# A change to a kernel

A Trainium2 kernel in raw Bass. Each change is traced through the code before it is run; then its result is given, and at the end why.

## The inputs

From the reference program:

~~~python
D_MODEL = 1024
BATCH = 1
SEQ = 128
DEPTH = 2
DEC_BATCH = 1
DEC_SEQ = 256
PAST_LEN = 128
GRID_W = 64
N_MIXERS = 2
N_HEADS = 16
N_KV_HEADS = 4
HEAD_DIM = D_MODEL // N_HEADS
Q_PER_KV = N_HEADS // N_KV_HEADS
ROPE_THETA = 10000.0
Q_BLOCK = 128
POOL_WINDOWS = (2, 4, 8, 16)
N_POOL_GROUPS = len(POOL_WINDOWS)
POOL_GROUP_DIM = D_MODEL // N_POOL_GROUPS
N_EXPERT_GROUPS = 4
EXPERTS_PER_GROUP = 8
N_EXPERTS = N_EXPERT_GROUPS * EXPERTS_PER_GROUP
TOP_K_IN_GROUP = 2
D_EXPERT = D_MODEL // 4
N_ATTN_LAYERS = (DEPTH + N_MIXERS - 1) // N_MIXERS
N_POOL_LAYERS = DEPTH // N_MIXERS
N_MOD = 6
EPS = 1e-6
kernel_name = "hybrid_diffusion_gqa_pool_hmoe_step"
F32 = jnp.float32
_drawn_inputs = setup_inputs
def setup_inputs(seed: int = 0) -> dict:
    key = jax.random.key(seed)
    ks = jax.random.split(key, 24)
    def nrm(k, shape, s):
        return jax.random.normal(k, shape, F32) * s
    dq = (N_HEADS + 2 * N_KV_HEADS) * HEAD_DIM
    return {
        "x_prompt": nrm(ks[0], (BATCH, SEQ, D_MODEL), 1.0),
        "x_sample": nrm(ks[1], (DEC_BATCH, DEC_SEQ, D_MODEL), 1.0),
        "c": nrm(ks[2], (DEC_BATCH, D_MODEL), 1.0),
        "cache_k": nrm(ks[3], (DEC_BATCH, N_ATTN_LAYERS, PAST_LEN, N_KV_HEADS, HEAD_DIM), 1.0),
        "cache_v": nrm(ks[4], (DEC_BATCH, N_ATTN_LAYERS, PAST_LEN, N_KV_HEADS, HEAD_DIM), 1.0),
        "c_ctx": nrm(ks[5], (D_MODEL,), 1.0),
        "norm_mix_g": 1.0 + nrm(ks[6], (DEPTH, D_MODEL), 0.02),
        "norm_ffn_g": 1.0 + nrm(ks[7], (DEPTH, D_MODEL), 0.02),
        "ada_w": nrm(ks[8], (DEPTH, D_MODEL, N_MOD * D_MODEL), D_MODEL ** -0.5),
        "ada_b": nrm(ks[9], (DEPTH, N_MOD * D_MODEL), 0.02),
        "attn_w_qkv": nrm(ks[10], (N_ATTN_LAYERS, D_MODEL, dq), D_MODEL ** -0.5),
        "attn_q_norm": 1.0 + nrm(ks[11], (N_ATTN_LAYERS, HEAD_DIM), 0.02),
        "attn_k_norm": 1.0 + nrm(ks[12], (N_ATTN_LAYERS, HEAD_DIM), 0.02),
        "attn_w_o": nrm(ks[13], (N_ATTN_LAYERS, N_HEADS * HEAD_DIM, D_MODEL), (N_HEADS * HEAD_DIM) ** -0.5),
        "pool_w": nrm(ks[14], (N_POOL_LAYERS, N_POOL_GROUPS, POOL_GROUP_DIM, POOL_GROUP_DIM), POOL_GROUP_DIM ** -0.5),
        "pool_scale": 1.0 + nrm(ks[15], (N_POOL_LAYERS, D_MODEL), 0.1),
        "moe_w_group": nrm(ks[16], (DEPTH, D_MODEL, N_EXPERT_GROUPS), D_MODEL ** -0.5),
        "moe_w_expert": nrm(ks[17], (DEPTH, N_EXPERT_GROUPS, D_MODEL, EXPERTS_PER_GROUP), D_MODEL ** -0.5),
        "moe_w_gate": nrm(ks[18], (DEPTH, N_EXPERTS, D_MODEL, D_EXPERT), D_MODEL ** -0.5),
        "moe_w_up": nrm(ks[19], (DEPTH, N_EXPERTS, D_MODEL, D_EXPERT), D_MODEL ** -0.5),
        "moe_w_down": nrm(ks[20], (DEPTH, N_EXPERTS, D_EXPERT, D_MODEL), D_EXPERT ** -0.5),
    }
def setup_inputs(seed=0):
    import zlib
    import numpy as np
    out = dict(_drawn_inputs(seed))
    spreads = {}
    factors = {'attn_q_norm': 3.36}
    for name, (base, spread) in spreads.items():
        noise = np.random.default_rng([zlib.crc32(name.encode()), seed]).standard_normal(out[name].shape)
        drawn = base * np.exp(spread * noise) if base else spread * noise
        out[name] = __import__('jax').numpy.asarray(drawn.astype(out[name].dtype))
    for name, factor in factors.items():
        out[name] = (out[name] * factor).astype(out[name].dtype)
    return out
~~~

## The kernel

This version passes the check below. Parts that the changes do not touch are left out, as marked.

~~~python
from contextlib import ExitStack
import numpy as np
import concourse.bass as bass
from concourse import mybir
F32 = mybir.dt.float32
U32 = mybir.dt.uint32
ALU = mybir.AluOpType
ACT = mybir.ActivationFunctionType
AX = mybir.AxisListType
P = 128
D = 1024
KD = D // P
NTOK = 384
TT = NTOK // P
CTX = 128
# ... lines 16 to 18 left out
KEYS = 512
NE, NG, EPG = 32, 4, 8
FE = 256
# ... lines 22 to 26 left out
RING = 4
SLOTS = RING + 2
# ... lines 29 to 60 left out
    put("tiles", np.arange(NT)[None, :] * TC)
# ... lines 62 to 76 left out
    tiles = [[], [], []]
# ... lines 78 to 95 left out
def build(nc, x_prompt, x_sample, c, cache_k, cache_v, c_ctx, norm_mix_g, norm_ffn_g, ada_w, ada_b,
# ... lines 97 to 99 left out
    with ExitStack() as ctx:
        def sb(name, shape, dt=F32):
            return ctx.enter_context(nc.sbuf_tensor(name, shape, dt))
        def sem(name):
            return ctx.enter_context(nc.semaphore(name))
        ring = sb("ring", [P, RING, 3 * KD * FE])
        adaw = sb("adaw", [P, 2, KD, ACH])
        xT = sb("xT", [P, KD, NTOK])
        hT = sb("hT", [P, KD, NTOK])
# ... lines 109 to 122 left out
        ss = sb("ss", [P, 64])
# ... lines 124 to 146 left out
        probs = low[:, o:o + 4 * 2 * NTOK].rearrange("p (u j t) -> p u j t", u=4, j=2)
        high = ring[:, 2:4, :].rearrange("p a b -> p (a b)")
        wo = high[:, 0:KD * D].rearrange("p (k n) -> p k n", k=KD)
# ... lines 150 to 165 left out
        sq = free[:, 0:KD * NTOK].rearrange("p (k n) -> p k n", k=KD)
        sums = free[:, 3200:3200 + NTOK]
        rows_out = free[:, 0:TT * D].rearrange("p (t d) -> p t d", t=TT)
        bands = free[:, 0:NBAND]
        BAND_AT = {1: (0, SPAN), 2: (4 * SPAN, SPAN), 0: (8 * SPAN, CTX)}
# ... lines 171 to 178 left out
        diff = cc[:, 0:KD * NTOK].rearrange("p (k t) -> p k t", k=KD)
        poolw = hT[:, :, :].rearrange("p k t -> p (k t)")[:, 0:2 * D].rearrange("p (g k n) -> p g k n", g=4, k=2)
        flat_h = hT[:, :, :].rearrange("p k t -> p (k t)")
# ... lines 182 to 187 left out
        IN_X = KD * NTOK // (2 * FE)
        sixth_gu = [xT[:, :, :].rearrange("p k t -> p (k t)"), adas[:, 2:4, :].rearrange("p a n -> p (a n)")]
# ... lines 190 to 192 left out
        bank = [ctx.enter_context(nc.psum_tensor(f"bank{i}", [P, 512], F32)) for i in range(3)]
        pairs = [ctx.enter_context(nc.psum_tensor(f"bank{i}", [P, 2, 512], F32)) for i in (3, 5)]
        bank += [pair[:, i, :] for pair in pairs for i in range(2)]
# ... lines 196 to 202 left out
        ada_mm, ada_copied, ada_vec, mods_ready = map(sem, ("ada_mm", "ada_copied", "ada_vec", "mods_ready"))
# ... lines 204 to 209 left out
        sc_mm, sc_max, sc_exp, sc_normed = map(sem, ("sc_mm", "sc_max", "sc_exp", "sc_normed"))
        pt_mm, pt_copied, pt3_mm, pt3_copied, pv_mm, o_copied = map(sem, (
            "pt_mm", "pt_copied", "pt3_mm", "pt3_copied", "pv_mm", "o_copied"))
        side_mm, side_copied = sem("side_mm"), sem("side_copied")
        mix_mm = {n: sem(f"mix_mm{n}") for n in (0, 2)}
        x_new = {n: sem(f"x_new{n}") for n in (0, 2)}
# ... lines 216 to 224 left out
        s_win = [sem(f"s_win{b}") for b in range(SLOTS)]
        s_wout = [sem(f"s_wout{b}") for b in range(SLOTS)]
        s_last_half = sem("s_last_half")
        WIN_DMAS = [16] * RING + [16, 32]
        WOUT_DMAS = [16] * RING + [32, 16]
# ... lines 230 to 249 left out
            "xg_mm", "xgT_ready", "gu_mm", "silu_ready", "hid_ready", "hid_mm", "hidT_ready", "down_mm", "y_ready"))
        s_xin = [[sem(f"s_xin{t}{k}") for k in range(2)] for t in range(TT)]
        std_t = sem("std_t")
# ... lines 253 to 259 stand in the diff
        SIDE = {7: ("q", 0), 8: ("q", 1), 11: ("k", 0)}
        SIDE.update({4 * n + 6: ("o", n) for n in range(NU // 4)})
        SIDE_STEPS = sorted(SIDE)
# ... lines 263 to 269 stand in the diff
        PT_BANK, PT3_BANK = 1, 7
        POOL_ORDER = tuple(range(KD))
        POOL_BANKS = (6, 7, 3, 4, 5, 6, 7, 3)
        DIFF_BANKS = (3, 4, 5, 6, 7, 3, 4, 5)
# ... lines 274 to 279 stand in the diff
        @block.sync
        def _(sp):
            def load_ada(i):
                if ADA_PRIOR[i] >= 0:
                    sp.wait_ge(ada_mm, ADA_PRIOR[i] + 1)
                sp.dma_start(ada_place[ADA_AT[i]], ada_w[i // NCH, i % NCH]).then_inc(s_adaw[ADA_SIGNAL[i]], 16)
            def load_in(l, e, b, arrived):
                w = moe_w_in[l, bass.ds(e, 1)].rearrange("o p n -> (o p) n")
                if b < RING:
                    sp.dma_start(ring[:, b, 0:2 * KD * FE], w).then_inc(arrived, 16)
                elif b == RING:
                    sp.dma_start(more_gu, w).then_inc(arrived, 16)
                else:
                    sp.dma_start(sixth_gu[0], w[:, 0:IN_X * 2 * FE]).then_inc(arrived, 16)
                    sp.dma_start(sixth_gu[1], w[:, IN_X * 2 * FE:KD * 2 * FE]).then_inc(arrived, 16)
            def load_out(l, e, b, arrived):
                w = moe_w_out[l, bass.ds(e, 1)].rearrange("o p n -> (o p) n")
                if b < RING:
                    sp.dma_start(ring[:, b, 2 * KD * FE:], w).then_inc(arrived, 16)
                elif b == RING:
                    for j in range(2):
                        sp.dma_start(more_down[j], w[:, j * D:(j + 1) * D]).then_inc(arrived, 16)
                else:
                    sp.dma_start(sixth_down, w).then_inc(arrived, 16)
            def load_expert(l, b):
                load_in(l, b, b, s_win[b])
                load_out(l, b, b, s_wout[b])
# ... lines 307 to 319 left out
            sp.wait_ge(ada_mm, 5)
            sp.dma_start(wo.rearrange("p k n -> p (k n)"), attn_w_o).then_inc(s_wo, 16)
            for i in range(8, 2 * NCH - 3):
# ... lines 323 to 339 stand in the diff
                        load_expert(l, b)
                    sp.wait_ge(x_sum, TT)
                    load_in(l, RING, RING, s_win[RING])
                sp.wait_ge(hb_mm, l * 6 + 6)
                load_out(l, RING, RING, s_wout[RING])
                if l == 0:
                    sp.wait_ge(s_rowsout, 48)
                    sp.dma_start(bands, bands_in).then_inc(s_bands, 16)
                    sp.wait_ge(ada_vec, 3)
                sp.wait_ge(x1_mm, l * 6 + 6)
                sp.wait_ge(xg_mm, l * NE + 1)
                load_in(l, RING + 1, RING + 1, s_win[RING + 1])
                load_out(l, RING + 1, RING + 1, s_wout[RING + 1])
                def refill_in(s, b):
                    sp.wait_ge(gu_mm, s + (l * NE + 1 - SLOTS))
                    load_in(l, s, b, s_win[b])
                def refill_out(s, b):
                    sp.wait_ge(down_mm, s + (l * NE + 1 - SLOTS))
                    load_out(l, s, b, s_wout[b])
# ... lines 359 to 371 left out
                for half, arrived in enumerate((s_win[b], s_last_half)):
                    columns = slice(half * KD * FE, (half + 1) * KD * FE)
                    sp.dma_start(ring[:, b, columns], moe_w_in[l, NE - 1, :, columns]).then_inc(arrived, 16)
                refill_out(NE - 2, (NE - 2) % SLOTS)
                refill_out(NE - 1, b)
                def load_extra(j):
# ... lines 378 to 380 left out
                    load_in(l, e, EXTRA_SLOT, xs_w[l])
                    load_out(l, e, EXTRA_SLOT, xs_w[l])
# ... lines 383 to 400 left out
        def _(pool):
# ... lines 402 to 414 left out
            row_limit, res_limit = pool.to_reg(2 * NTOK - 1), pool.to_reg(4 * NTOK - 1)
            for l in range(2):
                if l == 0:
                    pool.wait_ge(ada_mm, 21)
# ... lines 419 to 487 left out
        def _(act):
            A = nc.scalar
# ... lines 490 to 497 left out
            for i in range(2):
                A.activation(condT[:, :, 30 + i], gains[:, 40 + 8 * i:48 + 8 * i], ACT.Silu).then_inc(cond_ready, 1)
            act.wait_ge(s_const, 16)
            for n, t in enumerate(QTILES):
# ... lines 502 to 505 left out
                A.activation(free[:, t * D:(t + 1) * D], xtok[:, t, :], ACT.Square,
                             accum_out=ss[:, t:t + 1]).then_inc(ss_ready, 1)
                act.wait_ge(ss_ready, n + 1)
                A.activation(ss[:, 4 + t:5 + t], ss[:, t:t + 1], ACT.Sqrt, scale=1.0 / D, bias=C("eps")).then_inc(std_x, 1)
            def set_copy(n):
                act.wait_ge(ada_mm, SETS[n + 1])
                A.activation(adas[:, n, :], bank[SET_BANK[n]][:, :], ACT.Copy).then_inc(ada_copied, 1)
            for n in range(6):
                act.wait_ge(xt_mm, n + 1)
                t, q = n // 2, n % 2
                A.activation(xT[:, 4 * q:4 * q + 4, t * P:(t + 1) * P],
                             bank[4 + n % 2][:, :].rearrange("p (k t) -> p k t", k=4), ACT.Copy).then_inc(xt_copied, 1)
            set_copy(0)
            for g in range(9):
# ... lines 520 to 522 left out
                A.activation(qkv[:, t, n * 512:(n + 1) * 512], b[:, :], ACT.Copy).then_inc(qkv_copied, 1)
# ... lines 524 to 528 left out
                A.activation(tmp[0][:, n * 512:n * 512 + w], b[:, 0:w], ACT.Square).then_inc(qkv_sq, 1)
                if g == 8:
                    n_k = 0
                    for (kind, kt, _), b in zip(TURNED, TURNED_BANKS):
                        if kind == "k":
# ... lines 534 to 536 left out
                            for (parity, kv) in ((0, 0), (1, 0), (0, 1), (1, 1)):
                                last = A.activation(kT[64 * parity:64 * parity + 64, kv::2, (kt + 1) * P:(kt + 2) * P],
                                                    four[64 * kv:64 * kv + 64], ACT.Copy)
                            last.then_inc(k_copied, 1)
                if g == 6:
                    set_copy(1)
                if n == 2:
                    act.wait_ge(qk_ms, g // 3 + 1)
                    A.activation(ss[:, 40:60], ss[:, 20:40], ACT.Sqrt).then_inc(qk_std, 1)
            sides = 0
            for u in range(STEPS):
                if u < NU:
                    t, kv, i = UNITS[u]
                    nk = P if t == 0 else 3 * P
                    act.wait_ge(sc_max, u + 1)
                    if u >= 4:
                        act.wait_ge(pt_mm, u - 3)
# ... lines 554 to 565 stand in the diff
                    act.wait_ge(pt3_mm, v + 1)
                    if v >= 4:
                        act.wait_ge(pv_mm, v // 4)
                    A.activation(probsT[:, kv % 2, 2, 256 * i:256 * i + 256], bank[PT3_BANK][:, 0:256], ACT.Copy)\
# ... lines 570 to 574 left out
                if u in SIDE:
                    job = SIDE[u]
                    four = bank[0][:, :].rearrange("p (k t) -> p k t", k=4)
                    if job[0] == "o":
                        t, c2 = UNITS[4 * job[1]][0], job[1] % 2
                        act.wait_ge(pv_mm, job[1] + 1)
                        A.activation(hT[:, 4 * c2:4 * c2 + 4, t * P:(t + 1) * P], four, ACT.Copy).then_inc(o_copied, 1)
                    else:
                        sides += 1
                        act.wait_ge(side_mm, sides)
                        if job[0] == "q":
                            A.activation(qT[:, 4 * job[1]:4 * job[1] + 4, 0:P], four, ACT.Copy).then_inc(side_copied, 1)
                        else:
                            for (parity, kv) in ((0, 0), (1, 0), (0, 1), (1, 1)):
                                last = A.activation(kT[64 * parity:64 * parity + 64, kv::2, 0:P],
                                                    four[64 * kv:64 * kv + 64, 0:2], ACT.Copy)
                            last.then_inc(side_copied, 1)
            def norm_act(n):
# ... lines 593 to 595 left out
                for i in range(KD):
                    k = POOL_ORDER[i] if n == 2 else i
                    act.wait_ge(x_new[n], (KD + k + 1, 0, 2 * (i + 1))[n])
                    A.activation(sq[:, i], xT[:, k, :], ACT.Square).then_inc(sq_ready, 1)
                act.wait_ge(st_mm, m * 3 + 1)
                A.activation(sums, bank[STAT_BANKS[m]][:, 0:NTOK], ACT.Copy).then_inc(std_ready, 1)
                act.wait_ge(st_mm, m * 3 + 2)
                A.activation(ss[:, 8:11], bank[STAT_BANKS[m]][:, NTOK:NTOK + TT], ACT.Sqrt, scale=1.0 / (32 * D), bias=C("eps"))\
                    .then_inc(std_ready, 1)
            def modulate_act(n, l, scale, shift, place):
                for k in range(KD):
                    act.wait_ge(xr_ready, n // 2 * KD + k + 1)
                    A.activation(place(k), hT[:, k, CTX:NTOK], ACT.Identity, bias=mod(l, shift, k, 1),
                                 scale=mod(l, scale, k, 1)).then_inc(h_new, 1)
            for l in range(2):
                if l:
                    A.activation(ss[:, 7:8], C("eps"), ACT.Sqrt)
                    def square(n):
                        t = TILES_BACK[n]
                        act.wait_ge(x_sum, n + 1)
                        A.activation(junk, xtok[:, t, :], ACT.Square, accum_out=ss[:, t:t + 1]).then_inc(ss_ready, 1)
                        act.wait_ge(ss_ready, TT + n + 1)
                        A.activation(ss[:, 4 + t:5 + t], ss[:, t:t + 1], ACT.Sqrt, scale=1.0 / D, bias=C("eps"))\
                            .then_inc(std_t, 1)
                    def raw(n):
                        t, q = TILES_BACK[n // 2], n % 2
                        act.wait_ge(xt_mm, 6 + n + 1)
                        A.activation(xT[:, 4 * q:4 * q + 4, t * P:(t + 1) * P],
# ... lines 624 to 632 left out
                    for k in range(0, KD, 2):
                        act.wait_ge(df_mm, k + 1)
                        for cond, a, b in CONDS:
                            last = A.activation(diff[:, k, a:b], bank[DIFF_BANKS[k]][:, a:b], ACT.Identity,
                                                bias=constant[:, k, cond:cond + 1], scale=mod(1, 1, k, cond))
# ... lines 638 to 641 left out
                modulate_act(2 * l, l, 4, 3, lambda k: hT[:, k, CTX:NTOK])
                act.wait_ge(lgT_mm, l + 1)
                A.activation(rt[0:NG + NE, 160:160 + NTOK], bank[7][0:NG + NE, 0:NTOK], ACT.Copy).then_inc(lgT_copied, 1)
                if l == 0:
                    act.wait_ge(s_out, 32)
                for n in range(6):
                    t, q = n // 2, n % 2
                    act.wait_ge(hb_mm, l * 6 + n + 1)
                    A.activation(rows_out[:, t, :].rearrange("p (k q) -> p q k", k=KD)[:, 64 * q:64 * q + 64, :],
# ... lines 651 to 656 left out
                A.activation(rt[:, 112:124], rt[:, 112:124], ACT.Exp).then_inc(gexp, 1)
                act.wait_ge(apart, l + 1)
                A.activation(rt[:, 136:139], rt[:, 136:139], ACT.Exp).then_inc(texp, 1)
                def keep(n):
# ... lines 661 to 666 stand in the diff
                    act.wait_ge(gu_mm, l * NE + s + 1)
                    if old:
                        act.wait_ge(hid_ready, l * NE + s - 1)
                    A.activation(gated[:, p], bank[p][:, 0:P], ACT.Silu).then_inc(silu_ready, 1)
                silu(0, 0, old=False)
                for s in range(1, RING + 2):
                    silu(s, s % 2, old=s > 1)
                loops = (NE - RING - 2) // 2
                with act.Fori(0, loops) as r:
                    for b in range(2):
                        silu(r * 2 + (RING + 2 + b), b)
                act.wait_ge(x_down[l], 1)
                n_extra = act.value_load(extra_e[0:1, EXTRA:EXTRA + 1], min_val=0, max_val=EXTRA)
                def extra(j):
                    act.wait_ge(x_products[l], j * 3 + 2)
                    A.activation(gated[:, 0], bank[0][:, 0:P], ACT.Silu).then_inc(x_silu[l], 1)
                extra_tiles(act, n_extra, extra)
                act.wait_ge(results_in, l + 1)
                for t in TILES_BACK if l == 0 else range(TT):
                    act.dma_start(parts[t][:, 1], res_dram[l][NTOK + t * P:NTOK + (t + 1) * P, :]).then_inc(s_xin[t][1], 16)
                if l == 0:
                    set_copy(3)
# ... lines 689 to 693 left out
        def _(dve):
# ... lines 695 to 698 left out
            def scale_x(n):
                t = QTILES[n]
                dve.wait_ge(std_x, n + 1)
                order(V.reciprocal(ss[:, 12 + t:13 + t], ss[:, 4 + t:5 + t]))
                V.tensor_scalar(dg[:, t], ident, ss[:, 12 + t:13 + t], None, ALU.mult).then_inc(dgx_ready, 1)
            def turned(n):
                dve.wait_ge(hn_mm, n + 1)
                t, q = QTILES[n // 2], n % 2
                V.tensor_copy(hT[:, 4 * q:4 * q + 4, t * P:(t + 1) * P],
# ... lines 708 to 730 left out
            dve.wait_ge(ada_vec, 1)
            modulation(0, 0, 0, 2)
            scales(0, 1, 0)
            V.memset(ss[:, 15:16], 0.0).then_inc(mods_ready, 1)
            dve.wait_ge(hn_copied, 6)
            for cond, a, b in reversed(CONDS):
                for k in range(KD):
                    V.tensor_scalar(hT[:, k, a:b], hT[:, k, a:b], mod(0, 1, k, cond), mod(0, 0, k, cond),
# ... lines 739 to 742 left out
            def qk_stats(g):
                dve.wait_ge(qkv_sq, 3 * g + 3)
                V.tensor_reduce(ss[:, 20:40], tmp[0].rearrange("p (h d) -> p h d", d=HD), AX.X, ALU.add)\
                    .then_inc(qk_summed, 1)
                dve.wait_ge(qk_summed, g + 1)
                V.tensor_scalar(ss[:, 20:40], ss[:, 20:40], 1.0 / HD, EPS, ALU.mult, ALU.add).then_inc(qk_ms, 1)
            def qk_norm(g):
                t = QTILES[g]
                dve.wait_ge(qk_std, g + 1)
                order(V.reciprocal(ss[:, 20:40], ss[:, 40:60]))
                qk = qkv[:, t, 0:NORMED].rearrange("p (h d) -> p h d", d=HD)
                dve.wait_ge(qkv_copied, 3 * g + 3)
                order(V.tensor_tensor(qk, qk, ss[:, 20:40].unsqueeze(2).to_broadcast([P, 20, HD]), ALU.mult))
# ... lines 756 to 783 left out
            for u in range(STEPS):
                if u < NU:
                    nk = P if UNITS[u][0] == 0 else 3 * P
# ... lines 787 to 793 stand in the diff
                    nk = P if UNITS[v][0] == 0 else 3 * P
                    dve.wait_ge(sc_exp, v + 1)
                    order(V.reciprocal(rt[:, 64 + 2 * (v % 4):66 + 2 * (v % 4)], rt[:, 2 * v:2 * v + 2]))
                    for j in range(2):
                        c = 64 + 2 * (v % 4) + j
                        last = V.tensor_scalar(probs[:, v % 4, j, 0:nk], probs[:, v % 4, j, 0:nk], rt[:, c:c + 1], None,
                                               ALU.mult)
                    last.then_inc(sc_normed, 1)
                if 2 <= u < NU + 2:
                    v = u - 2
                    t, kv, i = UNITS[v]
# ... lines 805 to 812 left out
                if u == MODS_STEP:
                    dve.wait_ge(ada_vec, 2)
                    modulation(1, 0, 2, 5)
                    scales(0, 4, 16)
                    V.memset(ss[:, 16:17], 0.0).then_inc(mods_ready, 1)
                if u in WO_STEPS:
                    d = WO_STEPS[u]
                    dve.wait_ge(mix_mm[0], d + 1)
                    V.scalar_tensor_tensor(xT[:, d, CTX:NTOK], bank[WO_BANKS[d % 2]][:, 0:NTOK - CTX], mod(0, 2, d, 1),
                                           xT[:, d, CTX:NTOK], ALU.mult, ALU.add).then_inc(x_new[0], 1)
            for d in range(KD):
                dve.wait_ge(mix_mm[0], KD + d + 1)
                V.scalar_tensor_tensor(xT[:, d, 0:CTX], bank[3 + d % 2][:, 0:CTX], mod(0, 2, d, 0),
                                       xT[:, d, 0:CTX], ALU.mult, ALU.add).then_inc(x_new[0], 1)
            def add_pooled():
                for i, k in enumerate(POOL_ORDER):
                    dve.wait_ge(mix_mm[2], i + 1)
                    for cond, a, b in CONDS:
                        V.scalar_tensor_tensor(xT[:, k, a:b], bank[POOL_BANKS[i]][:, a:b], mod(1, 2, k, cond),
                                               xT[:, k, a:b], ALU.mult, ALU.add).then_inc(x_new[2], 1)
            def norm_dve(n, l, scale, shift, place):
                m = n // 2
                dve.wait_ge(std_ready, m * 2 + 2)
                order(V.reciprocal(ss[:, 12:15], ss[:, 8:11]))
                V.tensor_tensor(dg[:, :, :], ident.unsqueeze(1).to_broadcast([P, TT, P]),
                                ss[:, 12:15].unsqueeze(2).to_broadcast([P, TT, P]), ALU.mult).then_inc(root_ready, 1)
                rstd = bank[STAT_BANKS[m]][:, 0:NTOK]
                dve.wait_ge(st_mm, m * 3 + 3)
                V.tensor_tensor(hT[:, 0, :], xT[:, 0, :], rstd, ALU.mult).then_inc(xr_ready, 1)
                for k in range(KD):
                    if k + 1 < KD:
                        V.tensor_tensor(hT[:, k + 1, :], xT[:, k + 1, :], rstd, ALU.mult).then_inc(xr_ready, 1)
                    dve.wait_ge(xr_ready, m * KD + k + 1)
                    V.tensor_scalar(place(k), hT[:, k, 0:CTX], mod(l, scale, k, 0), mod(l, shift, k, 0),
                                    ALU.mult, ALU.add).then_inc(h_ctx, 1)
            def pick(values, mark, rev, best, n):
                shape = [P, TT, n]
                order(V.tensor_reduce(best, values, AX.X, ALU.max))
                order(V.tensor_tensor(mark, values, best.unsqueeze(2).to_broadcast(shape), ALU.is_equal))
                order(V.tensor_tensor(mark, mark, rev.unsqueeze(1).to_broadcast(shape), ALU.mult))
                order(V.tensor_reduce(rt[:, 108:111], mark, AX.X, ALU.max))
                order(V.tensor_tensor(mark, mark, rt[:, 108:111].unsqueeze(2).to_broadcast(shape), ALU.is_equal))
            def router(l):
# ... lines 856 to 875 left out
                over, full = rt[0:NE, 152:153], rt[0:NE, 48:48 + NTOK // TC - 1]
                order(V.tensor_tensor(full, bank[6][0:NE, 128:129].to_broadcast([NE, NTOK // TC - 1]),
                                      C("full")[0:NE], ALU.is_gt))
                V.tensor_reduce(over, full, AX.X, ALU.add).then_inc(over_ready, 1)
# ... lines 880 to 890 left out
                for k, mark in enumerate((first, second)):
                    order(V.tensor_tensor(mark, mark, work, ALU.mult))
                    order(V.tensor_reduce(rt[:, 36 + 3 * k:39 + 3 * k], mark, AX.X, ALU.add))
# ... lines 894 to 896 left out
                                      C("tiles").unsqueeze(1).to_broadcast(by_tile), ALU.is_ge))
                order(V.tensor_reduce(tile_at, in_tile, AX.X, ALU.add))
                order(V.tensor_scalar(tile_at, tile_at, float(TC), -float(TC), ALU.mult, ALU.add))
                order(V.tensor_tensor(place_at, rt[:, 36:42], tile_at, ALU.subtract))
                V.tensor_tensor(in_tile, C("tiles").unsqueeze(1).to_broadcast(by_tile),
                                tile_at.unsqueeze(2).to_broadcast(by_tile), ALU.is_equal)
# ... lines 903 to 907 left out
                order(V.tensor_reduce(gbest, ge.rearrange("p (t g) -> p t g", t=TT), AX.X, ALU.add))
# ... lines 909 to 915 left out
                order(V.tensor_scalar(at, name, NTOK - NONE, -float(NTOK), ALU.is_ge, ALU.mult))
# ... lines 917 to 921 left out
                order(V.tensor_scalar(wm[:, :, 1], at, CTX - NONE, None, ALU.is_lt))
# ... lines 923 to 927 left out
                order(V.tensor_reduce(rt[0:1, 80:80 + EXTRA], count, AX.X, ALU.add))
# ... lines 929 to 933 left out
            def experts(l):
# ... lines 935 to 987 left out
                def extra(j):
# ... lines 989 to 1004 left out
                    dve.wait_ge(x_down[l], j + 2)
                    V.scalar_tensor_tensor(yout[:, 0], bank[4][:, :], wcur[:, 0, 0:1], yout[:, 0], ALU.mult, ALU.mult)\
# ... lines 1007 to 1017 stand in the diff
                dve.wait_ge(std_t, n + 1)
                order(V.reciprocal(ss[:, 12 + t:13 + t], ss[:, 4 + t:5 + t]))
# ... lines 1020 to 1022 left out
                V.tensor_scalar(part, part, ss[:, 12 + t:13 + t], None, ALU.mult).then_inc(band_ready, 1)
# ... lines 1024 to 1034 left out
            V.memset(ss[:, 18:19], 0.0).then_inc(mods_ready, 1)
# ... lines 1036 to 1043 left out
            dve.wait_ge(ada_vec, 4)
            vectors_of(3, 1, 4 * KD + KD // 2, 6 * KD)
            scales(1, 4, 24)
            V.memset(ss[:, 16:17], 0.0).then_inc(mods_ready, 1)
            scale_tile(2)
            for k in range(1, KD, 2):
                dve.wait_ge(df_mm, k + 1)
                for cond, a, b in CONDS:
                    last = V.tensor_scalar(diff[:, k, a:b], bank[DIFF_BANKS[k]][:, a:b], mod(1, 1, k, cond),
# ... lines 1053 to 1056 left out
            norm_dve(2, 1, 4, 3, lambda k: hT[:, k, 0:CTX])
            router(1)
# ... lines 1059 to 1063 left out
        def _(pe):
# ... lines 1065 to 1068 left out
            def ada(i):
                n = set_of(i)
                c = 30 - 2 * (i - SETS[n])
                if i == 0:
                    pe.wait_ge(cond_ready, 2)
                pe.wait_ge(s_adaw[ADA_SIGNAL[i]], 16 * ADA_USE[i])
                out = bank[SET_BANK[n]]
                w = ada_place[ADA_AT[i]].rearrange("p (k n) -> p k n", k=KD)
                for half in range(2):
                    for j in range(4):
                        k = 4 * half + j
                        last = T.matmul(out[32 * j:32 * j + 32, :], condT[:, k, c:c + 32], w[:, k],
                                        start=i == SETS[n] and half == 0, stop=i + 1 == SETS[n + 1] and half == 1,
                                        skip_group_check=True)
                last.then_inc(ada_mm, 1)
            def vectors(n):
                pe.wait_ge(ada_copied, n + 1)
                a, b = SETS[n], SETS[n + 1]
                out = bank[VECTOR_BANK[n]][:, 8 * a:8 * b].rearrange("p (c j x) -> p j c x", j=4, x=2)
                for j in range(4):
                    last = T.matmul(out[:, j], adas[:, n, j * P:(j + 1) * P],
                                    C("sel")[:, 0:2 * (b - a)].rearrange("p (c x) -> p c x", x=2), start=True, stop=True)
                last.then_inc(ada_vec, 1)
# ... lines 1092 to 1112 left out
            for i in range(4):
                ada(i)
# ... lines 1115 to 1117 left out
            vectors(0)
# ... lines 1119 to 1135 left out
            for g in range(9):
# ... lines 1137 to 1140 left out
                for k in range(KD):
# ... lines 1142 to 1145 left out
                    last = T.matmul(bank[5 + g % 3][:, :], hT[:, k, t * P:(t + 1) * P], wqkv[n][:, k, :],
# ... lines 1147 to 1153 left out
                if g in AFTER_QKV:
                    ada(AFTER_QKV[g])
# ... lines 1156 to 1158 left out
            vectors(1)
            ada(10)
            pe.wait_ge(qk_copied, 4)
            pe.wait_ge(k_copied, 3)
            def side_free(u):
# ... lines 1164 to 1168 left out
                if job[0] == "o":
                    pe.wait_ge(o_copied, job[1] + 1)
# ... lines 1171 to 1173 left out
            for u in range(STEPS):
                if u < NU:
                    t, kv, i = UNITS[u]
                    keys = slice(0, P) if t == 0 else slice(P, KEYS)
                    if u >= 2:
                        pe.wait_ge(sc_exp, u - 1)
# ... lines 1180 to 1186 stand in the diff
                if u in ADA_STEPS:
                    ada(ADA_STEPS[u])
                if u in SIDE and SIDE[u][0] == "o":
                    n = SIDE[u][1]
                    t, kv, _ = UNITS[4 * n]
                    side_free(u)
                    pe.wait_ge(pt_copied, 4 * n + 4)
                    if t:
                        pe.wait_ge(pt3_copied, 4 * n + 4)
                    nb = 1 if t == 0 else 3
                    for k in range(nb):
                        for a in range(2):
# ... lines 1199 to 1204 left out
                if 2 <= u < NU + 2:
                    v = u - 2
                    t = UNITS[v][0]
# ... lines 1208 to 1210 left out
                    for k in range(1 if t == 0 else 2):
                        for j in range(2):
                            last = T.transpose(bank[PT_BANK][:, (2 * k + j) * P:(2 * k + j + 1) * P],
                                               probs[:, v % 4, j, k * P:(k + 1) * P], ident)
                    last.then_inc(pt_mm, 1)
                    if t:
                        if v:
                            pe.wait_ge(pt3_copied, v)
                        for j in range(2):
                            last = T.transpose(bank[PT3_BANK][:, j * P:(j + 1) * P], probs[:, v % 4, j, 2 * P:3 * P], ident)
# ... lines 1221 to 1230 left out
                if u in WO_STEPS:
                    d = WO_STEPS[u]
                    if d == 0:
# ... lines 1234 to 1241 stand in the diff
                        last = T.matmul(bank[WO_BANKS[d % 2]][:, 0:NTOK - CTX], wo[:, k, d * P:(d + 1) * P], hT[:, k, CTX:NTOK],
                                        start=k == 0, stop=k == KD - 1)
# ... lines 1244 to 1249 stand in the diff
                    last = T.matmul(bank[3 + d % 2][:, 0:CTX], wo[:, k, d * P:(d + 1) * P], hT[:, k, 0:CTX],
                                    start=k == 0, stop=k == KD - 1)
                last.then_inc(mix_mm[0], 1)
            def busy(n):
                for _ in range(n):
                    T.matmul(bank[0][:, 0:P], ident, ident, start=True, stop=True)
            def norm_pe(n):
                if n == 2:
                    pe.wait_ge(x_new[2], 8)
                m = n // 2
                stat = bank[STAT_BANKS[m]]
                for k in range(KD):
                    pe.wait_ge(sq_ready, m * KD + k + 1)
                    j = 32 * (k % 4)
                    last = T.matmul(stat[j:j + 32, 0:NTOK], ones[:, 0:32], sq[:, k], start=k < 4, stop=k >= 4,
# ... lines 1265 to 1267 left out
                for t in range(TT):
                    last = T.matmul(stat[:, NTOK + t:NTOK + t + 1], sums[:, t * P:(t + 1) * P], ones[:, 0:1],
                                    start=True, stop=True)
                last.then_inc(st_mm, 1)
                pe.wait_ge(root_ready, m + 1)
                T.matmul(stat[:, 0:NTOK], ones, dg[:, :, :].rearrange("p t n -> p (t n)"),
                         start=True, stop=True).then_inc(st_mm, 1)
# ... lines 1275 to 1282 stand in the diff
                for k in range(KD):
                    pe.wait_ge(h_new, l * KD + k + 1)
                    pe.wait_ge(h_ctx, l * KD + k + 1)
                    last = T.matmul(bank[7][0:NG + NE, 0:NTOK], wr[:, l, k, :], hT[:, k, :], start=k == 0, stop=k == KD - 1)
# ... lines 1287 to 1292 left out
                def rows_by_token(n):
# ... lines 1294 to 1296 left out
                    for k in range(4):
                        last = T.transpose(bank[4 + n % 2][:, k * P:(k + 1) * P], hT[:, 4 * q + k, t * P:(t + 1) * P], ident)
# ... lines 1299 to 1305 stand in the diff
                    for j in range(t + 1):
                        T.matmul(bank[6][:, t * NE:(t + 1) * NE], upper if j == t else ones, both[:, j],
                                 start=j == 0, stop=j == t)
# ... lines 1309 to 1314 left out
                for m, sel in enumerate((upper, ident)):
                    last = T.matmul(bank[7][0:32, 160:160 + NE], over.to_broadcast([NE, 32]), sel[0:NE, 0:NE],
                                    start=m == 0, stop=m == 1)
# ... lines 1318 to 1324 stand in the diff
                        pe.wait_ge(hb_copied, l * 6 + 6)
                    else:
                        pe.wait_ge(x1_copied, l * 6 + n - 1)
                    for k in range(4):
                        last = T.transpose(bank[4 + n % 2][:, k * P:(k + 1) * P], xT[:, 4 * q + k, t * P:(t + 1) * P], ident)
                    last.then_inc(x1_mm, 1)
                for n in range(6 if l else 4):
                    if n > 1:
                        busy(1)
                    keep(n)
                busy(2 if l else 5)
                pe.wait_ge(slots_ready, l * 12 + 6)
                for i in range(6):
# ... lines 1338 to 1346 stand in the diff
                last.then_inc(tab_mm, 1)
                def gate_rows():
                    for b, cond in ((7, 1), (6, 0)):
                        for a in range(2):
                            for j in range(4):
                                last = T.matmul(bank[b][64 * a:64 * a + 64, j * P:(j + 1) * P],
                                                mod(l, 5, 4 * a + j, cond).to_broadcast([P, 64]), ident,
# ... lines 1354 to 1367 left out
                def gate_up(s, p, b, turn, old=True):
                    pe.wait_ge(xgT_ready, l * NE + s + 1)
                    weights_wait(b, turn, s_win, WIN_DMAS)
# ... lines 1371 to 1378 left out
                def gate_up_mm(p, b, steps=range(KD)):
                    w = sixth_gu if b == RING + 1 else [more_gu if b == RING else ring[:, b, 0:2 * KD * FE]]
                    w = [part.rearrange("p (k g f) -> p k g f", g=2, f=FE) for part in w]
                    xk = xgT[:, p].rearrange("p (i a c) -> p i a c", i=4, a=2)
                    for k in steps:
                        for a in range(2):
                            last = T.matmul(bank[p][64 * a:64 * a + 64, 0:2 * P], xk[:, k % 4, k // 4],
                                            w[k // IN_X if b > RING else 0][:, k % IN_X if b > RING else k, :, a * P:(a + 1) * P], start=k == 0, stop=k == KD - 1,
# ... lines 1387 to 1393 left out
                def down(s, p, b, turn, old=True):
                    pe.wait_ge(hidT_ready, l * NE + s + 1)
                    weights_wait(b, turn, s_wout, WOUT_DMAS)
# ... lines 1397 to 1399 left out
                def down_products(p, b):
                    w = ring[:, b, 2 * KD * FE:] if b < RING else sixth_down
                    w = more_down if b == RING else [w[:, j * D:(j + 1) * D] for j in range(2)]
# ... lines 1403 to 1416 left out
                busy(2)
# ... lines 1418 to 1447 left out
                if l == 0:
# ... lines 1449 to 1488 left out
                    for i, k in enumerate(POOL_ORDER):
# ... lines 1490 to 1493 left out
                        if i >= 5:
                            pe.wait_ge(x_new[2], 2 * (i - 4))
# ... lines 1496 to 1529 left out
~~~

## The check

Each version is built for the chip and then run in the instruction-level simulator with its race detector on. The run must end, and the outputs must be finite and agree with the reference within bounds. A version can fail by a data race, a semaphore race, a deadlock, NaN or inf, wrong values, a read of memory that it has not written, or a refusal by the build. The simulator fills memory that was never written with NaN and refuses most reads of bytes that still belong to an earlier tile.

## Change 1, to the kernel above

~~~diff
--- before.py
+++ after.py
@@ -253,7 +253,7 @@
         results_in, extras_over, gates_mm, y_order = map(sem, ("results_in", "extras_over", "gates_mm", "y_order"))
         x1_mm, x1_copied, gates_read, x_sum = map(sem, ("x1_mm", "x1_copied", "gates_read", "x_sum"))
         AFTER_QKV = {g: 3 + g for g in range(1, 7)}
-        ADA_STEPS = {2: 11, 3: 12, 4: 13, 5: 14, 7: 15, 9: 16, 11: 17, 13: 18, 15: 19, 17: 20}
+        ADA_STEPS = {2: 11, 3: 12, 4: 13, 5: 14, 7: 15, 9: 16, 11: 17}
         UNITS = [(t, kv, i) for t in (1, 2, 0) for kv in range(KVH) for i in range(2)]
         NU = len(UNITS)
         STEPS = NU + 4
@@ -263,7 +263,7 @@
         QK_NORM_STEP = 3
         MODS_STEP = 4
         WO_STEPS = {19 + d: d for d in range(KD)}
-        WO_BANKS = (7, 2)
+        WO_BANKS = (7, 4)
         QTILES = (1, 2, 0)
         TURNED = (("q", 1, 0), ("q", 1, 1), ("k", 1, 0), ("k", 0, 0), ("k", 2, 0), ("q", 2, 0), ("q", 2, 1))
         TURNED_BANKS = (3, 4, 5, 6, 5, 3, 4)
@@ -274,6 +274,10 @@
         TILES_BACK = (1, 2, 0)
         RAW_BANKS = (0, 1)
         STAT_BANKS = (6, 4)
+        def scores(u):
+            if UNITS[u][0]:
+                return pairs[u % 2]
+            return pairs[u % 2][:, 0, :].rearrange("p (j n) -> p j n", j=2)
         def mod(l, i, k, cond):
             return mods[:, l, i * KD + k, cond:cond + 1]
         block = ctx.enter_context(nc.Block())
@@ -323,17 +327,16 @@
                 load_ada(i)
             for l in range(2):
                 if l == 0:
-                    sp.wait_ge(ada_mm, 20)
-                    load_out(l, 3, 3, s_wout[3])
-                    sp.dma_start(ring[:, 3, KD * FE:2 * KD * FE], moe_w_in[l, 3, :, KD * FE:2 * KD * FE]).then_inc(s_win[3], 16)
-                    load_in(l, RING, RING, s_win[RING])
                     sp.wait_ge(pv_mm, NU // 4)
                     for b in range(2):
                         load_expert(l, b)
                     sp.wait_ge(mix_mm[0], 2 * KD)
                     load_expert(l, 2)
                     sp.dma_start(ring[:, 3, 0:KD * FE], moe_w_in[l, 3, :, 0:KD * FE]).then_inc(s_win[3], 16)
-                    sp.wait_ge(ada_vec, 2)
+                    sp.wait_ge(ada_mm, 20)
+                    sp.dma_start(ring[:, 3, KD * FE:2 * KD * FE], moe_w_in[l, 3, :, KD * FE:2 * KD * FE]).then_inc(s_win[3], 16)
+                    load_out(l, 3, 3, s_wout[3])
+                    load_in(l, RING, RING, s_win[RING])
                 else:
                     sp.wait_ge(extras_over, 1)
                     for b in range(RING):
@@ -554,12 +557,10 @@
                         if UNITS[u - 4][0]:
                             act.wait_ge(pt3_mm, u - 3)
                     for j in range(2):
-                        last = A.activation(probs[:, u % 4, j, 0:nk], pairs[u % 2][:, j, 0:nk], ACT.Exp,
+                        last = A.activation(probs[:, u % 4, j, 0:nk], scores(u)[:, j, 0:nk], ACT.Exp,
                                             bias=ss[:, 60 + 2 * (u % 2) + j:61 + 2 * (u % 2) + j],
                                             accum_out=rt[:, 2 * u + j:2 * u + j + 1])
                     last.then_inc(sc_exp, 1)
-                if u == 18:
-                    set_copy(2)
                 if 2 <= u < NU + 2 and UNITS[u - 2][0]:
                     v = u - 2
                     t, kv, i = UNITS[v]
@@ -661,6 +662,8 @@
                     t, q = n // 2, n % 2
                     act.wait_ge(x1_mm, l * 6 + n + 1)
                     A.activation(xtok[:, t, q * 512:(q + 1) * 512], bank[4 + n % 2][:, :], ACT.Copy).then_inc(x1_copied, 1)
+                if l == 0:
+                    set_copy(2)
                 for n in range(6):
                     keep(n)
                 def silu(s, p, old=True):
@@ -787,7 +790,7 @@
                     dve.wait_ge(sc_mm, u + 1)
                     if u >= 2:
                         dve.wait_ge(sc_exp, u - 1)
-                    V.tensor_reduce(ss[:, 60 + 2 * (u % 2):62 + 2 * (u % 2)], pairs[u % 2][:, :, 0:nk], AX.X, ALU.max,
+                    V.tensor_reduce(ss[:, 60 + 2 * (u % 2):62 + 2 * (u % 2)], scores(u)[:, :, 0:nk], AX.X, ALU.max,
                                     negate=True).then_inc(sc_max, 1)
                 if 1 <= u < NU + 1:
                     v = u - 1
@@ -1007,11 +1010,11 @@
                         .then_inc(x_moved[l], 1)
                 extra_tiles(dve, n_extra, extra)
             norm_dve(0, 0, 4, 3, lambda k: hT[:, k, 0:CTX])
+            router(0)
             dve.wait_ge(ada_vec, 3)
             modulation(2, 0, 5, 6)
             vectors_of(2, 1, 0, 4 * KD + KD // 2)
             V.memset(ss[:, 17:18], 0.0).then_inc(mods_ready, 1)
-            router(0)
             experts(0)
             def scale_tile(n):
                 t = TILES_BACK[n]
@@ -1180,7 +1183,7 @@
                     if t == 0:
                         pe.wait_ge(side_copied, 3)
                     for j in range(2):
-                        last = T.matmul(pairs[u % 2][:, j, 0:keys.stop - keys.start],
+                        last = T.matmul(scores(u)[:, j, 0:keys.stop - keys.start],
                                         qT[64 * j:64 * j + 64, 2 * kv + i, t * P:(t + 1) * P],
                                         kT[64 * j:64 * j + 64, kv, keys], start=True, stop=True)
                     last.then_inc(sc_mm, 1)
@@ -1234,8 +1237,6 @@
                         pe.wait_ge(s_wo, 16)
                         pe.wait_ge(o_copied, 4)
                         pe.wait_ge(pt3_copied, 16)
-                    if d == 1:
-                        pe.wait_ge(ada_copied, 3)
                     if d >= 2:
                         pe.wait_ge(x_new[0], d - 1)
                     for k in range(KD):
@@ -1244,6 +1245,8 @@
                     last.then_inc(mix_mm[0], 1)
             pe.wait_ge(o_copied, 6)
             for d in range(KD):
+                if d == 1:
+                    pe.wait_ge(x_new[0], KD)
                 if d >= 2:
                     pe.wait_ge(x_new[0], KD + d - 1)
                 for k in range(KD):
@@ -1275,8 +1278,7 @@
             for l in range(2):
                 norm_pe(2 * l)
                 if l == 0:
-                    pe.wait_ge(x_new[0], KD)
-                    vectors(2)
+                    ada(18)
                 busy(3 if l else 0)
                 if l == 0:
                     pe.wait_ge(s_wr, 160)
@@ -1299,7 +1301,10 @@
                     last.then_inc(hb_mm, 1)
                 for n in range(4):
                     rows_by_token(n)
-                busy(4)
+                if l:
+                    busy(4)
+                else:
+                    ada(19)
                 pe.wait_ge(picked, l + 1)
                 both = rt[:, 160 + 96 * 3:256 + 96 * 3].rearrange("p (t e) -> p t e", t=TT)
                 for t in range(TT):
@@ -1318,7 +1323,10 @@
                 last.then_inc(over_mm, 1)
                 rows_by_token(4)
                 rows_by_token(5)
-                busy(6 if l else 2)
+                if l:
+                    busy(6)
+                else:
+                    ada(20)
                 def keep(n):
                     t, q = n // 2, n % 2
                     if n < 2:
@@ -1338,9 +1346,11 @@
                     last = T.matmul(bank[3][:, 0:NT], at_place[:, i], in_tile[:, i], start=i == 0, stop=i == 5)
                 last.then_inc(tab_mm, 1)
                 if l == 0:
+                    vectors(2)
                     keep(4)
                     keep(5)
-                busy(6 if l else 1)
+                else:
+                    busy(6)
                 pe.wait_ge(slots_ready, l * 12 + 12)
                 for i in range(6):
                     last = T.matmul(bank[6][:, 0:NT], at_place[:, i], in_tile[:, i], start=i == 0, stop=i == 5)
~~~

### Trace

1. Hunks in order.
 - `ADA_STEPS`: chunks 18, 19 and 20 leave the attention steps.
 - `WO_BANKS`: (7, 2) becomes (7, 4).
 - New `scores(u)`: for `t == 0` it puts both heads into one bank of the pair, 256 columns each.
 - SP: loads for slots 3 and RING move behind `mix_mm[0]`; `ada_vec` 2 is dropped.
 - ACT: `Exp` reads `scores(u)`; `set_copy(2)` moves from step 18 to just before the keeps.
 - DVE: the max reads `scores(u)`; `router(0)` precedes the `ada_vec` 3 wait.
 - PE: the score matmul writes `scores(u)`; the `ada_copied` 3 wait goes; `x_new[0] >= KD` is added at the second `d == 1`; `ada(18)`, `ada(19)`, `ada(20)` and `vectors(2)` are placed in the norm and router phase, some in place of `busy`.

2. Chunk order. `ada(10)` runs before the steps, 11 to 17 run in steps 2 to 11, then 18 after `norm_pe(0)`, 19 after the first four `rows_by_token`, 20 after `rows_by_token(5)`. `last.then_inc(ada_mm, 1)` therefore still counts 1 to 21 in order, and `ada_mm >= 20` means chunk 19 is done.

3. Bank held by set 2. The removed pair `if d == 1: pe.wait_ge(ada_copied, 3)` and bank 2 in the old `WO_BANKS` indicate that set 2 accumulates in bank 2. Does a printed line write bank 2 before `set_copy(2)`? Attention uses 0, 1, 3 to 7; projection uses 7 and 4, then 3 and 4; statistics use 6; rows 4 and 5; router 6, 7 and 3; `busy` 0. None does. `SET_BANK` itself is left out.

4. Is bank 4 free for projection d = 1 at step 20? `UNITS` has 24 entries: u = 0 to 15 for tiles 1 and 2, u = 16 to 23 for tile 0. The last unit spanning both banks of `pairs[0]` (3 and 4) is u = 14. At u = 16 the PE executes `pe.wait_ge(sc_exp, u - 1)`, value 15, so unit 14 has been exponentiated, and its max before that. Units 16, 18, 20 and 22 then touch only bank 3, units 17 to 23 odd only bank 5. d = 3 waits `x_new[0] >= 2`, d = 7 waits 6. In the context loop d = 0 uses bank 3, d = 1 bank 4, now after `x_new[0] >= 8`. Bank 4 is ordered.

5. Shapes of `scores(u)`. For u = 16, `pairs[0][:, 0, :]` is 512 floats, viewed as [P, 2, 256]. With `nk = 128`, j = 0 takes columns 0:128 and j = 1 columns 256:384. Both heads now lie in one 2 KiB bank. ACT and DVE read the same view, so layouts agree.

6. Accumulation bits. Both matmuls carry `start=True, stop=True`. The second clears the bank's bits but no data, and neither adds afterwards, so values survive that rule.

7. Can the two matmuls write at the same time? The operands are `qT[64 * j:64 * j + 64, ...]` and `kT[64 * j:64 * j + 64, kv, keys]`. For j = 0 the contraction sits on partitions 0 to 63, for j = 1 on 64 to 127: two different row tiles of 64 rows, with an output of all 128 partitions. The Trainium skill's tensor-engine page says matmuls in distinct row groups run concurrently, starting a few nanoseconds apart. Its PSUM page says that different row tiles may not access one bank at the same time, that software must synchronise them, and that such writes into one bank and quadrant raise a collision or give wrong sums.

8. Is there anything between them? The loop is `for j in range(2): last = T.matmul(scores(u)[:, j, ...` with only `last.then_inc(sc_mm, 1)` behind it. No semaphore lies between j = 0 and j = 1. In-order start and completion does not keep two overlapping row tiles apart. For tiles 1 and 2, `pairs[u % 2][:, j, ...]` still gives j its own bank, 3 and 4 or 5 and 6, which was also the arrangement for tile 0 before. Disjoint columns do not help, as the conflict is per bank and quadrant. This occurs for every u from 16 to 23, 128 columns per matmul.

9. SP order. `load_expert(l, 2)` and the first third of ring 3 follow `mix_mm[0] >= 16`, after `wo` (8192 floats: all of ring 2 and 2048 of ring 3) is read. The other parts follow `ada_mm >= 20`, as before. Dropped `ada_vec` 2: the next loads sit behind `ada_mm` 20 and `hb_mm` 6, both raised by PE matmuls later than `vectors(1)`, and matmuls complete in program order. `s_win[3]` still gets two DMAs. Does SP block PE? Chunks 18 to 20 need only `load_ada`, which stands earlier on SP; `ADA_PRIOR` is left out.

10. Deadlock between ACT, PE and DVE. ACT `set_copy(2)` waits `ada_mm` 21, raised by `ada(20)` ahead of the PE keeps. PE `vectors(2)` waits `ada_copied` 3 and stands after `slots_ready` 6, which `router(0)` should supply; with the router now ahead of `dve.wait_ge(ada_vec, 3)` no cycle shows. Leaving the old order would have closed one.

11. Pool. `pool.wait_ge(ada_mm, 21)` is now met later. What Pool does behind it, in particular whether it supplies `s_wr`, which PE awaits before `ada(19)`, is left out; nothing printed makes a cycle.

12. `vectors(2)` bank. `VECTOR_BANK[2]` is left out. Its columns are 80 to 167. Were it bank 7, columns 160 to 167 would overlap the `over` product, whose DVE reader is also left out. `adas[:, 2]` is overwritten by `sixth_gu[1]` only after SP's `ada_vec` 3, which closes that access.

13. Weighing. Steps 2 to 6 and 9 to 10 close on printed lines, 11 and 12 cannot be decided. The fault on every schedule is steps 7 and 8: from unit 16 two row tiles write one PSUM bank with nothing to separate them. It precedes the moved ada work in time. The forecast is a PSUM bank conflict, reported as a race; the doubt is whether the simulator tracks row tiles inside the TensorE queue.

Verdict before the run: it fails with a data race (chance of passing: 36 in 100).

### Result

The version failed with a data race.

~~~text
PsumBankConflict: PSUM bank conflict (core 0): PE WRITE(bank3) and the earlier PE WRITE(bank3) both use PSUM bank 3, partitions 0-31, and nothing orders them: the earlier instruction is PE instruction #442 and engine PE is only synchronized with PE instructions through #433. PSUM collision: two Tensor Engine matmuls from different row tiles (stationary operands at SBUF partitions 0 and 64, tiling mode 64x128) write the same PSUM bank quadrant (partitions 0-127 and 0-127) without ordering. The PE array runs different row tiles of one tiling mode concurrently; on trn2 this is NRT error 1004 (PSUM_COLLISION) at 4 or more fp32 columns per matmul and silently wrong sums at 1-2 columns.
Prior Instruction I-3984 :  PE Matmult wait:S[side_copied]>=3 out=[dt.float32@bank3_set:[[1024, 128], [1, 128]]] in=[dt.float32@ring_set+4096:[[24576, 64], [1, 128]], dt.float32@ring_set:[[24576, 64], [1, 128]]] start_tensor_calc=True stop_tensor_calc=True tile_size=(64, 128) tile_position=(0, 0) 
Current Instruction I-3985 :  PE Matmult out=[dt.float32@bank3_set+256:[[1024, 128], [1, 128]]] in=[dt.float32@ring_set+1576960:[[24576, 64], [1, 128]], dt.float32@ring_set+1572864:[[24576, 64], [1, 128]]] start_tensor_calc=True stop_tensor_calc=True tile_size=(64, 128) tile_position=(64, 0)  update:S[sc_mm]++1
~~~

## Trying a fix

Steps 7 and 8 found it: I-3984 and I-3985 are unit 16's two score matmuls (waiting `side_copied` 3), row tiles 0 and 64, both in bank 3. `scores(u)` set it off; the second matmul needs a wait on the first's completion.

~~~diff
--- before.py
+++ after.py
@@ -209,4 +209,5 @@
         qk_mm, qk_copied, k_mm, k_copied = map(sem, ("qk_mm", "qk_copied", "k_mm", "k_copied"))
         sc_mm, sc_max, sc_exp, sc_normed = map(sem, ("sc_mm", "sc_max", "sc_exp", "sc_normed"))
+        sc_half = sem("sc_half")
         pt_mm, pt_copied, pt3_mm, pt3_copied, pv_mm, o_copied = map(sem, (
             "pt_mm", "pt_copied", "pt3_mm", "pt3_copied", "pv_mm", "o_copied"))
@@ -1187,4 +1188,7 @@
                                         qT[64 * j:64 * j + 64, 2 * kv + i, t * P:(t + 1) * P],
                                         kT[64 * j:64 * j + 64, kv, keys], start=True, stop=True)
+                        if t == 0 and j == 0:
+                            last.then_inc(sc_half, 1)
+                            pe.wait_ge(sc_half, u - 15)
                     last.then_inc(sc_mm, 1)
                 if u in ADA_STEPS:
~~~

For units 16 to 23 the first matmul raises `sc_half` to 1 through 8, and PE waits for `u - 15` before the second, so the row tiles no longer overlap. `sc_mm` keeps its counts, and no other engine enters the wait. One semaphore more is needed. The doubt left is a hidden fault in the moved ada work: the left-out `VECTOR_BANK` and Pool's wait for `ada_mm` 21. Chance of passing: 72 in 100.

The patched version passed the check.

The run confirms that ordering the two tile 0 matmuls is enough for the check, and that the moved ada work hides no second fault that it sees; the patched version was not run on a chip. The patch cures the fault and keeps every line of the change. It gives up the overlap of the two row tiles in units 16 to 23, and spends one semaphore.

## Why change 1 failed

The deciding rule stands in the Trainium skill's PSUM page: different row tiles may not write one bank and quadrant at the same time, and software must order them. Before the change `pairs[u % 2][:, j, ...]` gave each head its own bank.

A chip would be expected to raise the same fault: the page reports an error at 4 or more fp32 columns, and each matmul writes 128 (not run).

The trace in hindsight. Steps 7 and 8 decided it, and the run of the change bears them out.

Step 13 is false in "Steps 2 to 6 and 9 to 10 close on printed lines". `SET_BANK` (step 3), `KVH` (step 4), `NCH` and `ADA_PRIOR` (step 9), `SETS`, and the increments of `slots_ready` and `picked` (step 10) are not printed. The columns "80 to 167" in step 12 likewise rest on unprinted `SETS`.

The closing doubt, whether the simulator tracks row tiles, is settled: it does. The doubts of steps 10 to 12 concern the moved ada work, which the patched version leaves as the change made it. That version passes in the simulator, which settles nothing about the chip.

To carry over. When a change packs the outputs of several matmuls into one PSUM bank, compare the start partitions of their SBUF operands: different row tiles of one tiling mode, here those starting at partitions 0 and 64, whose outputs share a bank and quadrant need separate banks, or a wait or an explicit drain between them, even with disjoint columns.
